# A change to a kernel

A Trainium2 kernel in raw Bass. Each change is traced through the code before it is run; then its result is given, and at the end why.

## The inputs

From the reference program:

~~~python
D_MODEL = 1024
BATCH = 1
SEQ = 256
DEPTH = 2
GRID_W = 64
CTX_LEN = 256
HEAD_DIM = 64
ATT_WIDTH = D_MODEL // 2
ML_WIDTH = D_MODEL // 4
POOL_WIDTH = D_MODEL - ATT_WIDTH - ML_WIDTH
MIX_WIDTH = ATT_WIDTH + ML_WIDTH + POOL_WIDTH
ATT_HEADS = ATT_WIDTH // HEAD_DIM
ATT_KV_HEADS = ATT_HEADS // 4
KV_WIDTH = ATT_KV_HEADS * HEAD_DIM
ML_HEADS = ML_WIDTH // HEAD_DIM
POOL_WINDOWS = (2, 4, 8, 16)
POOL_GROUPS = len(POOL_WINDOWS)
POOL_GROUP_DIM = POOL_WIDTH // POOL_GROUPS
N_GATES = 4 * ML_HEADS
IN_SPLITS = (ATT_WIDTH, KV_WIDTH, KV_WIDTH, ML_WIDTH, ML_WIDTH, ML_WIDTH, ML_WIDTH, N_GATES, POOL_WIDTH)
IN_WIDTH = sum(IN_SPLITS)
IN_OFFSETS = tuple(int(o) for o in np.cumsum(IN_SPLITS)[:-1])
D_FF = -(-8 * D_MODEL // (3 * 256)) * 256
Q_BLOCK = 128
CHUNK = 128
ROPE_THETA = 10000.0
EPS = 1e-6
F32 = jnp.float32
DEPTH_2 = 1
NORM_EPS = 1e-6
D_FF_2 = 2816
ATTN_HEAD_DIM = 64
ATTN_HEADS_PER_GROUP = 4
ATTN_GROUPS = ((128, 1), (512, 4), (2048, 16))
def setup_inputs(seed=0):
    out = dict(first_inputs(seed))
    for name, value in second_inputs(seed + 1).items():
        if name != "x":
            out[name + "_2"] = value
    return out
def setup_inputs(seed=0):
    import zlib
    import numpy as np
    out = dict(_drawn_inputs(seed))
    spreads = {}
    factors = {'q_norm': 8.0,
     'k_norm': 8.0,
     'ml_norm': 7.679,
     'gate_bias_2': 4.885,
     'rwkv_w2_2': 8.0,
     'rwkv_a0_2': 4.299,
     'rwkv_a2_2': 4.651,
     'rwkv_k_k_2': 5.367,
     'rwkv_k_a_2': 3.812,
     'rwkv_ln_w_2': 4.188,
     'rwkv_ln_b_2': 8.0,
     'ffn2_norm_2': 3.095}
    for name, (base, spread) in spreads.items():
        noise = np.random.default_rng([zlib.crc32(name.encode()), seed]).standard_normal(out[name].shape)
        drawn = base * np.exp(spread * noise) if base else spread * noise
        out[name] = jnp.asarray(drawn.astype(out[name].dtype))
    for name, factor in factors.items():
        out[name] = (out[name] * factor).astype(out[name].dtype)
    return out
~~~

## The kernel

This version passes the check below. Parts that the changes do not touch are left out, as marked.

~~~python
from contextlib import ExitStack
import numpy as np
import concourse.bass as bass
from concourse import mybir
F32 = mybir.dt.float32
F32R = mybir.dt.float32r
ALU = mybir.AluOpType
ACT = mybir.ActivationFunctionType
AX = mybir.AxisListType.X
P = 128
D = 1024
KT = D // P
T = 256
TA = 2 * T
HD = 64
DEPTH = 2
FF = 2816
FT = FF // P
ADA_UNITS, ADA_COLS = 24, 256
ADA_FIRST = 2 * D // ADA_COLS
ADA_TILES = 2 * KT
# ... lines 22 to 28 left out
UNIT = 2048
TPU = UNIT // P
RING = 3
W_SLOTS = 3
# ... lines 33 to 83 left out
        lo, hi = np.maximum(t - w // 2, 0), np.minimum(t + w // 2, T)
# ... lines 85 to 141 left out
for _l in range(DEPTH):
# ... lines 143 to 154 left out
STEPS = 16
# ... lines 156 to 164 left out
    for tt, (lo, hi) in ((0, a), (1, a), (0, b), (1, b), (2, a), (3, a), (2, b), (3, b)):
# ... lines 166 to 169 left out
def fill_steps(l, n):
    rest = len(FILL[l]) - EARLY[l]
    return range(EARLY[l] + n * rest // STEPS, EARLY[l] + (n + 1) * rest // STEPS)
def step_of(l, x):
    return -1 if x < EARLY[l] else next(n for n in range(STEPS) if x in fill_steps(l, n))
def fill_last_step(l, phase, i):
    return max([step_of(l, x) for x, p in enumerate(FILL[l]) if p[:2] == (phase, i)], default=-1)
# ... lines 177 to 179 left out
UNITS, FIRST_OF_KIND = [], {}
_count = {"split": 0, "raw": 0}
def load_next(name, i):
    kind = KIND[name]
    if i == 0:
        FIRST_OF_KIND[name] = _count[kind]
    UNITS.append((name, i, COLUMNS[name][i], kind, _count[kind]))
    _count[kind] += 1
# ... lines 188 to 193 stand in the diff
for _i in range(ADA_FIRST):
    load_next("ada0", _i)
for _l in range(DEPTH):
    load_all(f"tma{_l}")
    for _i in range(FILL_FROM):
        load_next(f"fm{_l}", _i)
    for _n in range(-1, STEPS):
# ... lines 201 to 213 stand in the diff
        for _i in range(len(COLUMNS[f"down{_l}_{_x}"])):
            load_next(f"down{_l}_{_x}", _i)
            if _l == 0 and _i < 2:
                for _a in ada_at_tile(_t + _f - 2 + _i):
                    load_next("ada1", _a)
# ... lines 219 to 225 stand in the diff
def groups(name, n, banks, act, dve, at=None):
    FIRST_GROUP[name] = len(GROUPS)
    for x in range(n):
        bank = (GROUPS[-1][0] + GROUPS[-1][1]) % 4 if GROUPS else 0
        bank += -bank % banks
        GROUPS.append((bank % 4 if at is None else at[x % len(at)], banks, act, dve))
def ffn_groups(r):
    n = TA if r == 0 else T
    for x, f in enumerate(FFN_PARTS[r]):
# ... lines 235 to 237 left out
for _l in range(DEPTH):
    groups(f"tma{_l}", 1, 4, 1, 1)
    for _i, (_tile, _full) in enumerate(FM_ORDER[:FILL_FROM]):
        _banks = 2 * (TA if _full else tokens_of(_l)) // 512
        groups(f"fm{_l}_{_i}", 1, _banks, 1, 1)
    groups(f"fill{_l}", sum(p[-1] for p in FILL[_l]), 1, 1, 0, FILL_BANKS)
    groups(f"out{_l}", KT, 1, 0, 1)
    ffn_groups(_l)
ffn_groups(2)
for _i in range(6):
    groups(f"qk_{_i}", 1, 1, 1 - _i % 2, _i % 2)
# ... lines 249 to 265 left out
for _u in SPLIT_UNITS:
    _n, _i = UNITS[_u][:2]
# ... lines 268 to 279 left out
    elif _n[:2] == "fm":
        _l = int(_n[2])
        _end = max(fill_group(_l, x) for x, p in enumerate(FILL[_l]) if p[:2] == ("fm", _i))
    elif _n[:3] == "tmb":
        _l = int(_n[3])
        _end = fill_group(_l, len(FILL[_l]) - 1) if _i else None
    elif _n == "attn_up":
        _end = FIRST_GROUP[_n] + 3
    else:
        _end = FIRST_GROUP[_n] + _i
    if _end is None:
        _own += 1
    RELEASE.append(("unit", _own) if _end is None else ("group", _end + 1))
SLOT, HAD = [], []
_last = [None] * (W_SLOTS + 1)
for _s, _u in enumerate(SPLIT_UNITS):
    _n, _i = UNITS[_u][:2]
    _free = 2 if (_n[:2] == "fm" and _i >= FILL_FROM) or _n[:3] == "tmb" else W_SLOTS
    _slot = min(range(_free), key=lambda j: -1 if _last[j] is None else _last[j])
    if _n[:3] == "tma" or (_n[:2] == "fm" and _i < FILL_FROM):
        _slot = {"tma": (0, 1), "fm": (2, 0)}[_n[:-1]][_i]
    if _n in ("attn_up", "rwkv_out"):
        _slot = W_SLOTS if _n == "attn_up" else _i % W_SLOTS
# ... lines 303 to 305 left out
NORMS = [(0, TA), (0, TA), (0, TA), (T, T)] + [(T, T)] * 5
LATE = {4: 5, 7: 7}
# ... lines 308 to 313 stand in the diff
        self.eng, self.sem, self.n = eng, sem, 0
    def __call__(self, ins):
# ... lines 316 to 318 left out
def build(nc, dram, out):
    ctx = ExitStack()
    with ctx:
        def sb(name, *shape):
            return ctx.enter_context(nc.sbuf_tensor(name, [P, *shape], F32))
        def sem(name):
            return ctx.enter_context(nc.semaphore(name))
# ... lines 326 to 334 left out
        mod = [sb(f"mod{x}", 48, 2) for x in range(DEPTH)]
# ... lines 336 to 338 left out
        root_col = sb("root_col", 8)
# ... lines 340 to 375 left out
        ps = ctx.enter_context(nc.psum_tensor("ps", [P, 8, 512], F32))
        def K(name):
            at, n = CONST_AT[name]
            return const[:, at:at + n]
        def C(name, j=0, n=1, rows=slice(0, P)):
            at, _ = PAR_AT[name]
            return par[rows, at + j:at + j + n]
# ... lines 383 to 391 left out
        rstd = a(TA)
# ... lines 393 to 395 left out
        par_in, const_in, first_in, x_in, second_in, lora2_in = (sem(f"{x}_in") for x in ("par", "const", "first", "x", "second", "lora2"))
# ... lines 397 to 403 left out
        def link(ins):
            links["dve"](ins)
# ... lines 406 to 463 left out
        def dve_split(dve, upto):
            while split_upto["dve"] < min(upto, len(SPLIT_UNITS)):
                s = split_upto["dve"]
                u = SPLIT_UNITS[s]
                cols = UNITS[u][2]
                dve.wait_ge(w_high, s + 1)
                dve.tensor_tensor(slots[SLOT[s]][:, 1, 0:cols], ring[:, u % RING, 0:cols], slots[SLOT[s]][:, 0, 0:cols],
                                  ALU.subtract).then_inc(w_low, 1)
                split_upto["dve"] += 1
# ... lines 473 to 481 left out
        def weight_tile(pe, o, s, at, cols, high, low, first, final):
            pe.matmul(o, slots[SLOT[s]][:, 0, at:at + cols], high, start=first, stop=False)
            pe.matmul(o, slots[SLOT[s]][:, 0, at:at + cols], low, start=False, stop=False)
            return pe.matmul(o, slots[SLOT[s]][:, 1, at:at + cols], high, start=False, stop=final)
        def token_tile(pe, o, s, at, cols, high, low, first, final):
            pe.matmul(o, high, slots[SLOT[s]][:, 0, at:at + cols], start=first, stop=False)
            pe.matmul(o, high, slots[SLOT[s]][:, 1, at:at + cols], start=False, stop=False)
            return pe.matmul(o, low, slots[SLOT[s]][:, 0, at:at + cols], start=False, stop=final)
        def pe_residual(pe, phase, h, c0, n, kt, norm=None, order=None, first=0, late=None):
            s0, g0 = FIRST_OF_KIND[phase], FIRST_GROUP[phase]
            order = order or list(range(kt))
            for m in range(KT):
                bank = GROUPS[g0 + m][0] if first and m < 2 else pe_group(pe, g0 + m)
                for x, k in enumerate(order):
                    if first and m < 2 and x < kt - first:
                        continue
                    if late is not None and (m, k) == (0, late[0]):
                        pe.wait_ge(*late[1:])
                    t = m * kt + x
                    if t % TPU == 0:
                        pe_weights(pe, s0 + t // TPU)
                    mm = weight_tile(pe, ps[:, bank, 0:n], s0 + t // TPU, t % TPU * P, P, h[:, k, 0, c0:c0 + n],
                                     h[:, k, 1, c0:c0 + n], x == 0, x == kt - 1)
                    if x == kt - 1:
# ... lines 506 to 513 stand in the diff
            for m in range(KT):
                if m < KT - 1 or norm is None:
                    dve_split(dve, s0 + ((m + 1) * kt - 1) // TPU + 1 + AHEAD)
                bank = GROUPS[g0 + m][0]
                dve.wait_ge(group_done, g0 + m + 1)
                for lo, hi, s in gates(m):
                    x = xT[:, m, c0 + lo:c0 + hi]
                    if phase[:5] in ("down2", "down3"):
                        y = stage_buf[:, m % 2, 0:T]
                        link(dve.scalar_tensor_tensor(out=y, in0=ps[:, bank, lo:hi], scalar=s, in1=rstd[:, 0:T], op0=ALU.mult, op1=ALU.mult))
                        ins = dve.tensor_tensor(x, x, y, ALU.add)
                        continue
                    ins = dve.scalar_tensor_tensor(out=x, in0=ps[:, bank, lo:hi], scalar=s, in1=x, op0=ALU.mult, op1=ALU.add)
                ins.then_inc(dve_emptied, 1)
                if norm in LATE and m >= 1:
                    dve_late_low(dve, norm, m - 1)
# ... lines 530 to 536 stand in the diff
            for m in range(KT):
                if m < KT - 1 or norm is None:
                    act_split(act, s0 + ((m + 1) * kt - 1) // TPU + 1 + AHEAD)
# ... lines 540 to 545 stand in the diff
                        act.activation(h_lat[:, m, 0, :], xT[:, m, T:TA], ACT.Copy, scale=gain_of(norm, m)).then_inc(h_high, 1)
            if norm is not None:
                act_split(act, s0 + (KT * kt - 1) // TPU + 1 + AHEAD)
        norm_sq, norm_add, norm_sum, norm_rt, norm_x = (sem(f"norm_{x}") for x in ("sq", "add", "sum", "rt", "x"))
        h_high, h_low = sem("h_high"), sem("h_low")
        x_ready = sem("x_ready")
        def act_square(act, r, m):
            c0, n = NORMS[r]
# ... lines 554 to 566 left out
        def norm_width(r):
            return TA if r == 4 else NORMS[r][1]
        def pool_sums(pool, r):
            n = norm_width(r)
            for m in range(1, KT - 1):
# ... lines 572 to 574 left out
                pool.tensor_tensor(square[:, 0, 0:n], square[:, 0, 0:n], square[:, square_at(r, m), 0:n], ALU.add).then_inc(norm_add, 1)
        first_add = sem("first_add")
        def dve_first_sums(dve):
            for m in range(1, KT):
# ... lines 579 to 581 left out
                dve.tensor_tensor(square[:, 0, :], square[:, 0, :], square[:, square_at(0, m), :], ALU.add).then_inc(first_add, 1)
        def pe_first_sum(pe):
            pe.wait_ge(first_add, KT - 1)
            pe.matmul(ps[:, 5, :], K("ones"), square[:, 0, :], start=True, stop=True).then_inc(norm_sum, 1)
        norm_rc, norm_bc = sem("norm_rc"), sem("norm_bc")
        def pe_column_sums(pe, r):
            tiles = NORMS[r][1] // P
            pe.wait_ge(norm_add, ADDS * SUMS[r])
            for at in (0, square_at(r, KT - 1)):
                if at:
                    pe.wait_ge(norm_sq, KT * SUMS[r] + KT)
                for tt in range(tiles):
# ... lines 594 to 604 stand in the diff
                return
            n = norm_width(r)
            pe.wait_ge(norm_add, ADDS * SUMS[r])
            pe.matmul(ps[:, 5, 0:n], K("ones"), square[:, 0, 0:n], start=True, stop=False)
            pe.wait_ge(norm_sq, KT * SUMS[r] + KT)
            pe.matmul(ps[:, 5, 0:n], K("ones"), square[:, square_at(r, KT - 1), 0:n], start=False, stop=True).then_inc(norm_sum, 1)
        def act_root_ready(act):
            act.activation(eps_col[:, 2:3], eps_col[:, 0:1], ACT.Sqrt)
        def act_root(act, r):
            _, n = NORMS[r]
            act.wait_ge(norm_sum, SUMS_DONE[r])
            root, width = (root_col, n // P) if r in COLUMN_NORMS else (rstd, n)
            act.activation(root[:, 0:width], ps[:, 5, 0:width], ACT.Sqrt, bias=eps_col[:, 0:1]).then_inc(norm_rt, 1)
        def norm_pieces(r):
            return [(s * T, s * T + T) for s in range(NORMS[r][1] // T)]
        PIECES = [KT * len(norm_pieces(r)) for r in range(len(NORMS))]
        NORM_X = np.cumsum([0] + [0 if r in (4, 5, 7) else n for r, n in enumerate(PIECES)]).tolist()
        SPLIT_NORMS = (0, 1, 2, 3, 5, 6, 7)
# ... lines 623 to 639 stand in the diff
                h, shift = low
                for x, (lo, hi) in enumerate(norm_pieces(r)):
                    dve.wait_ge(h_high, H_DONE[r] + m * per + x + 1)
                    src, high, o = dst(m, lo, hi), h[:, m, 0, lo:hi], h[:, m, 1, lo:hi]
                    if shift is None:
                        ins = dve.tensor_tensor(o, src, high, ALU.subtract)
                    else:
                        ins = dve.scalar_tensor_tensor(out=o, in0=src, scalar=shift(m, x), in1=high, op0=ALU.add, op1=ALU.subtract)
                    ins.then_inc(h_low, 1)
            first = FIRST_OF_KIND[f"tma{r // 2}"] if r in (0, 2) else None
# ... lines 650 to 657 stand in the diff
                elif m >= 1 and low is not None and (first is None or m > 1):
                    low_part(m - 1)
                if first is not None and m == 2:
                    dve_split(dve, first + 2)
        def act_high(act, r, src, h, shift):
            for m in range(KT):
                for x, (lo, hi) in enumerate(norm_pieces(r)):
                    act.wait_ge(norm_x, NORM_X[r] + m * (NORMS[r][1] // T) + x + 1)
                    if shift is None:
                        ins = act.activation(h[:, m, 0, lo:hi], src(m, lo, hi), ACT.Copy)
                    else:
                        ins = act.activation(h[:, m, 0, lo:hi], src(m, lo, hi), ACT.Identity, bias=shift(m, x))
# ... lines 670 to 675 stand in the diff
            dve.tensor_tensor(late_gain[:, :], C("final_norm", 0, KT), C("ffn1_norm", 0, KT), ALU.mult)
            link(dve.tensor_scalar(late_root[:, :], C("final_norm", 0, KT), 1.0 / 32, None, ALU.mult))
        def dve_late_low(dve, norm, m):
            dve.wait_ge(h_high, H_DONE[LATE[norm]] + m + 1)
            dve.scalar_tensor_tensor(out=h_lat[:, m, 1, :], in0=xT[:, m, T:TA], scalar=gain_of(norm, m), in1=h_lat[:, m, 0, :],
                                     op0=ALU.mult, op1=ALU.subtract).then_inc(h_low, 1)
        late_v, late_rt, up_scaled = sem("late_v"), sem("late_rt"), sem("up_scaled")
        def act_late_root(act, norm):
            if norm == 4:
                act.wait_ge(norm_sum, SUMS_DONE[4])
                act.activation(rstd[:, T:TA], ps[:, 5, 0:T], ACT.Sqrt, bias=eps_col[:, 0:1])
                act.activation(square[:, 0, 0:T], ps[:, 5, 0:T], ACT.Identity, scale=EPS, bias=eps_col[:, 3:4]).then_inc(norm_rt, 1)
                act.wait_ge(late_v, 1)
                act.activation(rstd[:, 0:T], rstd[:, 0:T], ACT.Sqrt).then_inc(late_rt, 1)
            else:
                act_root(act, norm)
        def dve_late_root(dve, norm):
            dve.wait_ge(norm_rt, SUMS[norm] + 1)
            if norm == 4:
                dve.tensor_tensor(rstd[:, 0:T], ps[:, 5, T:TA], square[:, 0, 0:T], ALU.add).then_inc(late_v, 1)
                link(dve.reciprocal(rstd[:, T:TA], rstd[:, T:TA]))
                dve.wait_ge(late_rt, 1)
            link(dve.reciprocal(rstd[:, 0:T], rstd[:, 0:T]))
        def dve_late_x(dve, m):
            x = xT[:, m, T:TA]
            dve.scalar_tensor_tensor(out=x, in0=x, scalar=C("final_norm", m), in1=rstd[:, T:TA], op0=ALU.mult, op1=ALU.mult)
        def pe_h_tile(pe, r, k):
            pe.wait_ge(h_low, H_DONE[r] + (k + 1) * (NORMS[r][1] // T))
# ... lines 704 to 716 left out
        AHEAD = W_SLOTS - 1
        h_gated = sem("h_gated")
        def hidden_done(r, x, f):
            return sum(FT for y in range(r)) + sum(FFN_PARTS[r][:x]) + f
        def pe_ffn(pe, r, norm, next_norm):
            hidden, h, n, c0 = ffn_operands(r)
            for x, f in enumerate(FFN_PARTS[r]):
                up = f"up{r}_{x}"
                for i in range(f):
# ... lines 726 to 728 left out
                    if r == 0 and x == 0 and i == 0:
                        for k in range(KT):
                            pe_h_tile(pe, norm, k)
# ... lines 732 to 737 stand in the diff
                        pe_weights(pe, s + 1)
                        second = pe_group(pe, g + 1)
                        for k in range(KT):
                            pe_h_tile(pe, norm, k)
                            for y, b in ((0, bank), (1, second)):
                                weight_tile(pe, ps[:, b, 0:n], s + y, k * P, P, h[:, k, 0, :], h[:, k, 1, :], k == 0, k == KT - 1)
                    for half in range(2):
# ... lines 745 to 747 left out
                        for k in range(KT):
                            if r != 1 and x == 0 and i == 0 and half == 0:
                                pe_h_tile(pe, norm, k)
                            mm = weight_tile(pe, o, s, (half * KT + k) * P, P, h[:, k, 0, :], h[:, k, 1, :], k == 0, k == KT - 1)
                        if r >= 2 and i == 0 and half == 0:
                            pe_square_sums(pe, {2: 4, 3: 7}[r])
# ... lines 754 to 759 stand in the diff
                        for a in ada_at_tile(tile):
                            pe_ada_unit(pe, ADA_UNITS + a)
                if r == 0 and x == len(FFN_PARTS[0]) - 1:
                    pe_ada_fold(pe, ADA_UNITS + ADA_FIRST - 1)
# ... lines 764 to 770 left out
        def act_ffn(act, r, next_norm):
            _, _, n, c0 = ffn_operands(r)
            for x, f in enumerate(FFN_PARTS[r]):
                up = f"up{r}_{x}"
                for i in range(f):
                    g = FIRST_GROUP[up] + i
                    act_split(act, FIRST_OF_KIND[up] + i + 1 + AHEAD)
# ... lines 778 to 787 left out
                    if r == 0:
                        for a in ada_at_tile(hidden_done(0, x, i)):
                            take_ada(act, ADA_UNITS + a, 7)
                final = x == len(FFN_PARTS[r]) - 1
                act_residual(act, f"down{r}_{x}", c0, n, next_norm if final else None)
        def dve_ffn(dve, r, gates, next_norm):
            hidden, _, n, c0 = ffn_operands(r)
            for x, f in enumerate(FFN_PARTS[r]):
                up = f"up{r}_{x}"
                for i in range(f):
                    g = FIRST_GROUP[up] + i
                    dve_split(dve, FIRST_OF_KIND[up] + i + 1 + AHEAD)
# ... lines 800 to 802 left out
                    if r >= 2:
# ... lines 804 to 806 left out
                        dve.tensor_tensor(stage_buf[:, i % 2, T:TA], up_banks(g, n)[0], rstd[:, 0:T], ALU.mult).then_inc(up_scaled, 1)
# ... lines 808 to 814 left out
                dve_residual(dve, f"down{r}_{x}", c0, n, gates, next_norm if x == len(FFN_PARTS[r]) - 1 else None)
        cond_at = COMMON_N + ONE_N
# ... lines 817 to 822 stand in the diff
            for k in range(KT):
                g = k % 4
                mm = pe.matmul(ps[32 * g:32 * g + 32, bank, 0:ADA_COLS], cond[:, k, :], w[:, k * ADA_COLS:(k + 1) * ADA_COLS],
                               start=(k < 4), stop=(k >= 4), tile_position=(0, 32 * g), skip_group_check=True)
            mm.then_inc(raw_done, 1)
        def ada_row(x):
            return (stage_buf if x < ADA_UNITS else square)[:, x % 2, 0:ADA_COLS]
        def ada_fold(pe, x, i):
            for m in range(2):
                at = ADA_FOLD + 4 * i + 2 * m
                mm = pe.matmul(ps[:, 7, at:at + 2], ada_row(x)[:, m * P:(m + 1) * P], K("fold")[:, 0:2], start=True, stop=True)
            return mm
        def take_ada(act, x, bank):
            act.wait_ge(raw_done, x + 1)
            act.activation(ada_row(x), ps[:, bank, 0:ADA_COLS], ACT.Copy).then_inc(ada_rows, 1)
# ... lines 838 to 840 left out
        def pe_ada(pe):
            pe.wait_ge(cond_ready, 2)
            pe_warm(pe, 3)
            for x in range(ADA_FIRST + 1):
                if x < ADA_FIRST:
                    if x >= 2:
                        pe.wait_ge(ada_rows, x - 1)
                    ada_products(pe, x, 4 + 2 * (x % 2))
                if x == 0:
                    pe.wait_ge(const_in, 16)
                else:
                    pe.wait_ge(ada_rows, x)
                    mm = ada_fold(pe, x - 1, x - 1)
                    if x == ADA_FIRST:
                        mm.then_inc(ada_cols, 1)
                if x < ADA_FIRST - 1:
# ... lines 857 to 859 left out
        def act_ada(act):
            for x in range(ADA_FIRST):
# ... lines 862 to 868 left out
                    act_root(act, 0)
                take_ada(act, x, 4 + 2 * (x % 2))
# ... lines 871 to 877 stand in the diff
                pe_ada_fold(pe, x - 1)
            ada_products(pe, x, 7)
# ... lines 880 to 885 left out
        def pool_load(pool, n):
            pool.dma_start(p_ring[:, n % 2, :], dram["w_ada1"][ADA_FIRST + n // 2, :, n % 2 * UNIT // 2:(n % 2 + 1) * UNIT // 2])\
# ... lines 888 to 890 left out
        def pool_ada(pool):
            units = ADA_UNITS - ADA_FIRST
# ... lines 893 to 895 left out
            for n in range(2 * units):
# ... lines 897 to 901 left out
                c = cond[:, n % 2 * HALF:(n % 2 + 1) * HALF, 1:2].broadcast_to([P, HALF, ADA_COLS])
                half = w.rearrange("p (k c) -> p k c", k=HALF)
                plink(pool.tensor_tensor(half, half, c, ALU.mult))
                plink(pool.tensor_tensor(w[:, 0:2 * ADA_COLS], w[:, 0:2 * ADA_COLS], w[:, 2 * ADA_COLS:], ALU.add))
                if n % 2:
                    plink(pool.tensor_tensor(w[:, 0:ADA_COLS], w[:, 0:ADA_COLS], p_sum[:, x % 2, :], ALU.add))
                pool.tensor_tensor(p_sum[:, x % 2, :], w[:, 0:ADA_COLS], w[:, ADA_COLS:2 * ADA_COLS], ALU.add).then_inc(p_acc, 1)
# ... lines 909 to 911 left out
        def pe_ada_sums(pe, x):
            pe.wait_ge(p_acc, 2 * x + 2)
            for m in range(2):
                at = ADA_FOLD + 4 * (ADA_FIRST + x) + 2 * m + 1
                mm = pe.matmul(ps[:, 7, at:at + 1], p_sum[:, x % 2, m * P:(m + 1) * P], K("ones")[:, 0:1], start=True, stop=True)
            mm.then_inc(p_taken, 1)
        def act_copy(act):
            return lambda o, i: act.activation(o, i, ACT.Copy)
# ... lines 920 to 926 stand in the diff
            part, i, name = (1, 0, "norm_mix") if first else (4, 1, "norm_ffn")
# ... lines 928 to 933 stand in the diff
            _, n = unit_tokens(layer, FM_ORDER[i][1])
            bank = GROUPS[FIRST_GROUP[f"fm{layer}_{i}"]][0]
            return ps[:, bank + m, 0:n] if n == TA else ps[:, bank, m * n:(m + 1) * n]
        def pe_project(pe, layer):
            s0, g = FIRST_OF_KIND[f"tma{layer}"], FIRST_GROUP[f"tma{layer}"]
            bank = pe_group(pe, g)
            for k in range(KT):
                s = s0 + 2 * k // KT
# ... lines 942 to 951 left out
            for i, (tile, full) in enumerate(FM_ORDER[:FILL_FROM]):
# ... lines 953 to 987 left out
        def evacuate_project(eng, copy, mine, split, layer, me, gate_rows):
            s0, g = FIRST_OF_KIND[f"fm{layer}"], FIRST_GROUP[f"tma{layer}"]
# ... lines 990 to 1097 left out
        def act_qk_roots(act, layer):
            act.wait_ge(qk_ss, QK_SUMS[layer + 1])
            if layer == 0:
                act.wait_ge(ada_cols, 2)
# ... lines 1102 to 1109 left out
        def dve_qk_tile(dve, layer, step):
# ... lines 1111 to 1118 left out
            dve.tensor_tensor(a, a, t, ALU.add).then_inc(qk_r, 1)
        def dve_qk_scales(dve, layer):
# ... lines 1121 to 1124 left out
            dve.tensor_copy(key_rows, qk_scale[:, 4].rearrange("p t b -> p (t b)").unsqueeze(2).broadcast_to([P, 8, HD])).then_inc(qk_kb, 1)
# ... lines 1126 to 1337 left out
        def pe_mlstm(pe, layer):
# ... lines 1339 to 1349 left out
            def sums(h):
# ... lines 1351 to 1354 left out
                for d in range(2):
                    for tt in ml_tiles(layer):
                        src = list(ml_sources(tt, d))
# ... lines 1358 to 1367 left out
            for h in range(4):
                hh = 4 * layer + h
                b = 64 * (h % 2)
                for s in range(4):
# ... lines 1372 to 1381 left out
                    pe.matmul(o, k[high], q[low], start=False, stop=False)
                    pe.matmul(o, k[low], q[high], start=False, stop=True).then_inc(ml_s, 1)
# ... lines 1384 to 1402 stand in the diff
            pe_pool_mix(pe, layer)
        def pe_readout(pe, layer):
            pe.wait_ge(ml_hn, layer + 1)
            for tt in ml_tiles(layer):
                for f in range(2):
                    mm = pe.transpose(ps[:, f, tt * P:(tt + 1) * P],
                                      hsum[:, tt, 2 * f:2 * f + 2, :].rearrange("p h v -> p (h v)"), K("ident"))
            mm.then_inc(ml_hT, 1)
        def act_gate_rows(act, layer):
            if layer == 0:
                act.wait_ge(first_in, 16)
                act.activation(sel[0:36], K("sel")[0:36].rearrange("p (h c) -> p h c", h=4), ACT.Copy)
# ... lines 1415 to 1417 left out
        def act_mlstm(act, layer):
# ... lines 1419 to 1433 left out
            for h in range(4):
                for s in range(4):
# ... lines 1436 to 1438 left out
                        act.wait_ge(ml_z, m + 1)
                        act.activation(ebuf[:, s % 2, d, lo:hi], ebuf[:, s % 2, d, lo:hi], ACT.Exp).then_inc(ml_e, 1)
# ... lines 1441 to 1447 stand in the diff
                    if step >= 1:
                        act_fill(act, layer, step - 1)
                    act_split(act, fill_upto(layer, step))
# ... lines 1451 to 1458 stand in the diff
            act.wait_ge(ml_hsum, layer + 1)
            t0 = ml_tiles(layer)[0]
# ... lines 1461 to 1471 left out
        def pool_mlstm(pool, layer):
            c0, _ = unit_tokens(layer, False)
            for h in range(4):
                for s in range(4):
                    for d in range(2):
# ... lines 1477 to 1479 left out
                        if lo <= s * P < hi:
                            diag = ebuf[:, s % 2, d, s * P:(s + 1) * P]
                            pool.tensor_tensor(diag, diag, K(f"tri{d}"), ALU.mult).then_inc(ml_ez, 1)
        def dve_gate_rows(dve, layer):
# ... lines 1484 to 1506 left out
            dve.tensor_tensor(B, B, M, ALU.add).then_inc(ml_rows, 1)
            dve.wait_ge(ml_rows, layer + 1)
            dve.scalar_tensor_tensor(out=ml_neg[32:36], in0=M, scalar=-1.0, in1=ml_neg[0:4], op0=ALU.mult, op1=ALU.subtract)
        def dve_mlstm(dve, layer):
# ... lines 1511 to 1517 left out
            def log_weights(n):
                h, s = n // 4, n % 4
                for d in range(2):
                    lo, hi = ml_range(s, d, c0)
                    dve.wait_ge(ml_nbs, 2 * (4 * layer + h) + d + 1)
                    dve.tensor_scalar(ebuf[:, s % 2, d, lo:hi], nb[:, h % 2, d, lo:hi], cols[:, 0, d, s, h:h + 1], 0.0,
                                      ALU.add, ALU.min).then_inc(ml_z, 1)
# ... lines 1525 to 1570 left out
            dve.tensor_tensor(hsum[:, t0:4], hnum[:, 0, t0:4], hnum[:, 1, t0:4], ALU.add).then_inc(ml_hsum, 1)
# ... lines 1572 to 1581 left out
            if layer == 0:
                dve.wait_ge(ada_cols, 2)
# ... lines 1584 to 1637 left out
        def pe_qkv(pe):
            s0, g0 = FIRST_OF_KIND["qk"], FIRST_GROUP["qk"]
# ... lines 1640 to 1688 left out
        def pool_rope(pool):
            for i in range(6):
# ... lines 1691 to 1693 left out
                pool.tensor_tensor(two(s_cos[i % 2]), qkT[:, 2 * i:2 * i + 2, :],
                                   K("cos2").unsqueeze(1).broadcast_to([P, 2, T]), ALU.mult).then_inc(sr_cos, 1)
        def dve_rope(dve, i):
# ... lines 1697 to 1700 left out
            dve.tensor_tensor(qkT[:, 2 * i:2 * i + 2, :], two(s_cos[i % 2]), two(s_sin[i % 2]), ALU.add).then_inc(sr_out, 1)
# ... lines 1702 to 1743 left out
        def act_lora_in(act):
            act.wait_ge(dve_emptied, DVE_EMPTIED[FIRST_GROUP["rkv"] + RKV_ORDER.index(RL + 2)])
# ... lines 1746 to 1811 left out
        def dve_dilated(dve, step):
            if step < len(S_UNITS):
# ... lines 1814 to 1817 left out
                dve.tensor_tensor(s_masked[:, 0:w], s_scores(w), K(f"see{S_UNITS[step][0]}"), ALU.add).then_inc(s_max, 1)
# ... lines 1819 to 1849 left out
        def act_second(act):
            first = FIRST_OF_KIND["rkv"]
# ... lines 1852 to 1870 left out
        def dve_second(dve):
            first = FIRST_OF_KIND["rkv"]
# ... lines 1873 to 1941 left out
        def pe_lengths(pe, g):
# ... lines 1943 to 1946 left out
            pe.matmul(ps[:, 2, :], K("blockones"), flat(e_rn), start=True, stop=True).then_inc(rw_ss, 1)
# ... lines 1948 to 1957 left out
        def pe_bonus(pe, g):
            pe.wait_ge(rw_rk, g + 1)
            pe.wait_ge(rw_sig, 2 * g + 2)
            pe.matmul(ps[:, 2, :], K("blockones"), flat(e_rn), start=True, stop=True).then_inc(rw_bon, 1)
# ... lines 1962 to 2297 left out
        def dve_masks(dve, g):
# ... lines 2299 to 2313 left out
            dve.tensor_tensor(g_T[:, :, 1, :], g_T[:, :, 1, :], all8(K("eye64")), ALU.add).then_inc(rw_T0, 1)
        def dve_level(dve, g, l):
            for half in range(2):
# ... lines 2317 to 2322 left out
                dve.tensor_tensor(t, t, u, ALU.add).then_inc(rw_T, 1)
# ... lines 2324 to 2343 left out
        def dve_output_take(dve, g):
# ... lines 2345 to 2353 left out
            dve.tensor_tensor(g_y, g_y, g_small[:, 1, :].unsqueeze(2).broadcast_to([P, 8, HD]), ALU.add).then_inc(gn_c, 1)
        def dve_output_sums(dve, g):
            dve.wait_ge(gn_sq, g + 1)
            dve.tensor_reduce(g_small[:, 2, :], g_sq, AX, ALU.add).then_inc(gn_ss, 1)
        def dve_output_norm(dve, g):
            dve.wait_ge(gn_rt, g + 1)
            link(dve.reciprocal(g_small[:, 3, :], g_small[:, 3, :]))
            dve.tensor_tensor(g_y, g_y, g_small[:, 3, :].unsqueeze(2).broadcast_to([P, 8, HD]), ALU.mult).then_inc(gn_n, 1)
# ... lines 2362 to 2459 left out
        mg_sum, mg_high, mg_low = (sem(f"mg_{x}") for x in ("sum", "high", "low"))
# ... lines 2461 to 2489 left out
        def pe_rwkv_out(pe):
            s0, g0 = FIRST_OF_KIND["rwkv_out"], FIRST_GROUP["rwkv_out"]
# ... lines 2492 to 2520 left out
        def dve_merge(dve):
            dve_attn_up(dve, 2)
            dve_attn_up(dve, 3)
            for i in range(4):
# ... lines 2525 to 2529 left out
                dve.tensor_tensor(y, y, ya[:, 2 * i:2 * i + 2, :], ALU.add).then_inc(mg_sum, 1)
# ... lines 2531 to 2567 left out
        def _(act):
            links["act"] = Chain(act, chains["act"])
            act.wait_ge(par_in, 16)
            act.activation(cond[:, :, 0:2], C("cond", 0, 16).rearrange("p (k s) -> p k s", s=2), ACT.Silu).then_inc(cond_ready, 1)
# ... lines 2572 to 2598 left out
            act_residual(act, "w_o", T, T, norm=7)
# ... lines 2600 to 2602 left out
        def _(dve):
# ... lines 2604 to 2609 left out
            for layer in range(DEPTH):
                c0, n = unit_tokens(layer, False)
                def before(layer=layer):
# ... lines 2613 to 2619 stand in the diff
                evacuate_project(dve, dve_copy(dve), dve_emptied, dve_split, layer, 1, dve_gate_rows)
                dve_mlstm(dve, layer)
                dve_attention(dve, layer)
# ... lines 2623 to 2628 stand in the diff
                    dve_late_gains(dve)
                dve_ffn(dve, layer, gate_of(layer, 5), 2 * layer + 2)
            dve_ffn(dve, 2, half, 6)
            dve_norm(dve, 6, h2_tile, plain("mix_norm"), (h_mix, None))
            evacuate_qkv(dve, dve_copy(dve), dve_emptied, dve_split, 1, dve_rope)
# ... lines 2634 to 2656 left out
        def _(sp):
# ... lines 2658 to 2669 left out
            for m in range(0, KT, 4):
                sp.wait_ge(norm_x, NORM_X[8] + m + 4)
# ... lines 2672 to 2763 left out
~~~

## The check

Each version is built for the chip and then run in the instruction-level simulator with its race detector on. The run must end, and the outputs must be finite and agree with the reference within bounds. A version can fail by a data race, a semaphore race, a deadlock, NaN or inf, wrong values, a read of memory that it has not written, or a refusal by the build. The simulator fills memory that was never written with NaN and refuses most reads of bytes that still belong to an earlier tile. The race detector takes semaphore waits and drains, with what follows from them, as order. Queue order serves between TensorE's matmuls and transposes, except in the row-tile case below; on another engine it does not order a compute instruction's write after an earlier compute instruction's read, whatever the distance. It also counts as data races, when nothing orders them, two engines on one PSUM bank and 32-partition quadrant, reads included; two matmuls from different row tiles of one tiling mode into one bank and quadrant; and two Pool instructions in which different Q7 cores both read or both write the same 16 partitions, the cores being counted from each operand's start partition. A wait on an engine's compute instruction covers its earlier compute instructions. Most reads of SBUF or PSUM bytes last written under another tensor's name are refused, padding included.

## Change 1, to the kernel above

~~~diff
--- before.py
+++ after.py
@@ -188,6 +188,7 @@
 def load_all(name):
     for i in range(len(COLUMNS[name])):
         load_next(name, i)
+ADA_STEPS = 13
 ADA_TILES_1 = 20
 def ada_at_tile(t):
     return range(min(ADA_FIRST, t * ADA_FIRST // ADA_TILES_1), min(ADA_FIRST, (t + 1) * ADA_FIRST // ADA_TILES_1))
@@ -201,13 +202,16 @@
         for _x, (_p, _i) in enumerate(FILL_UNITS):
             if fill_split_step(_l, _x) == _n:
                 load_next(f"{_p}{_l}", _i)
-        if _l == 0 and _n >= 0:
+        if _l == 0 and 0 <= _n < ADA_STEPS:
             load_next("ada0", ADA_FIRST + _n)
     load_all(f"out{_l}")
     _t = 0
     for _x, _f in enumerate(FFN_PARTS[_l]):
         for _i in range(_f):
             load_next(f"up{_l}_{_x}", _i)
+            if (_l, _x, _i) == (0, 0, 1):
+                for _a in range(ADA_FIRST + ADA_STEPS, ADA_UNITS):
+                    load_next("ada0", _a)
             if _l == 0:
                 for _a in ada_at_tile(_t + _i - 2) if _i >= 2 else []:
                     load_next("ada1", _a)
@@ -219,7 +223,6 @@
         _t += _f
 for _n, _, _ in PHASES[[n for n, _, _ in PHASES].index("up2_0"):]:
     load_all(_n)
-assert ADA_UNITS - ADA_FIRST == STEPS
 SPLIT_UNITS = [u for u, x in enumerate(UNITS) if x[3] == "split"]
 RAW_UNITS = [u for u, x in enumerate(UNITS) if x[3] == "raw"]
 GROUPS, FIRST_GROUP = [], {}
@@ -308,6 +311,7 @@
 SUMS = [0, 1, 2, 3, 4, None, 5, 6, 7]
 ADDS = KT - 2
 COLUMN_NORMS = [1, 2, 3, 6, 8]
+SPREAD = [sum(NORMS[x][1] // T for x in COLUMN_NORMS if x < r) for r in range(len(NORMS))]
 SUMS_DONE = [sum(x is not None for x in SUMS[:r + 1]) for r in range(len(SUMS))]
 class Chain:
     def __init__(self, eng, sem):
@@ -506,8 +510,13 @@
                         mm.then_inc(group_done, 1)
                     elif t % TPU == TPU - 1:
                         mm.then_inc(unit_done, 1)
+            if norm == 1:
+                ada_products(pe, ADA_GAP, ADA_GAP_BANKS[0])
             if norm is not None and norm not in LATE:
                 pe_square_sums(pe, norm)
+            if norm == 1:
+                for x, b in list(enumerate(ADA_GAP_BANKS))[1:]:
+                    ada_products(pe, ADA_GAP + x, b)
         def dve_residual(dve, phase, c0, n, gates, norm=None):
             s0, g0 = FIRST_OF_KIND[phase], FIRST_GROUP[phase]
             kt = FFN_PARTS[int(phase[4])][int(phase[6])] if phase[:4] == "down" else KT
@@ -530,7 +539,7 @@
             if norm in LATE:
                 dve_late_low(dve, norm, KT - 1)
             if norm is not None:
-                dve_split(dve, s0 + (KT * kt - 1) // TPU + 1 + AHEAD)
+                dve_split(dve, s0 + (KT * kt - 1) // TPU + 1 + AHEAD - (norm == 2))
         def act_residual(act, phase, c0, n, norm=None):
             s0, g0 = FIRST_OF_KIND[phase], FIRST_GROUP[phase]
             kt = FFN_PARTS[int(phase[4])][int(phase[6])] if phase[:4] == "down" else KT
@@ -540,6 +549,8 @@
                 if norm is not None:
                     if m == KT - 1 and norm not in LATE:
                         act_root_ready(act)
+                    if m == KT - 1 and norm == 1:
+                        take_ada(act, ADA_GAP, ADA_GAP_BANKS[0])
                     act.wait_ge(dve_emptied, DVE_EMPTIED[g0 + m])
                     act_square(act, norm, m)
                     if norm in LATE:
@@ -594,11 +605,14 @@
                     mm = pe.matmul(ps[:, 5, tt:tt + 1], square[:, at, tt * P:(tt + 1) * P], K("ones")[:, 0:1],
                                    start=(at == 0 and tt == 0), stop=(at > 0), skip_group_check=True)
             mm.then_inc(norm_sum, 1)
+            if r == 1:
+                pe_ada_fold(pe, ADA_GAP)
             pe.wait_ge(norm_rc, COLUMN_NORMS.index(r) + 1)
             for tt in range(tiles):
-                mm = pe.matmul(ps[:, 4, tt * P:(tt + 1) * P], root_col[:, tt:tt + 1].broadcast_to([P, P]), K("ident"),
+                mm = pe.matmul(ps[:, 4 + tt // 2, tt * P:(tt + 1) * P], root_col[:, tt:tt + 1].broadcast_to([P, P]), K("ident"),
                                start=True, stop=True)
-            mm.then_inc(norm_bc, 1)
+                if tt % 2:
+                    mm.then_inc(norm_bc, 1)
         def pe_square_sums(pe, r):
             if r in COLUMN_NORMS:
                 pe_column_sums(pe, r)
@@ -623,17 +637,14 @@
         H_DONE = {r: sum(PIECES[x] for x in SPLIT_NORMS if x < r) for r in SPLIT_NORMS}
         def dve_norm(dve, r, dst, scale, low=None, before=None):
             c0, n = NORMS[r]
-            if r == 2:
-                before()
             dve.wait_ge(norm_rt, SUMS[r] + 1)
             if r in COLUMN_NORMS:
-                roots = ps[:, 4, :]
+                roots = [ps[:, 4 + lo // T, lo:hi] for lo, hi in norm_pieces(r)]
                 dve.reciprocal(root_col[:, 0:n // P], root_col[:, 0:n // P]).then_inc(norm_rc, 1)
-                dve.wait_ge(norm_bc, COLUMN_NORMS.index(r) + 1)
             else:
-                roots = rstd
+                roots = [rstd[:, lo:hi] for lo, hi in norm_pieces(r)]
                 link(dve.reciprocal(rstd[:, 0:n], rstd[:, 0:n]))
-            if before is not None and r != 2:
+            if before is not None:
                 before()
             per = n // T
             def low_part(m):
@@ -650,8 +661,10 @@
             for m in range(KT + 1):
                 if m < KT:
                     for x, (lo, hi) in enumerate(norm_pieces(r)):
+                        if m == 0 and r in COLUMN_NORMS:
+                            dve.wait_ge(norm_bc, SPREAD[r] + x + 1)
                         dve.scalar_tensor_tensor(out=dst(m, lo, hi), in0=xT[:, m, c0 + lo:c0 + hi], scalar=scale(m, x),
-                                                 in1=roots[:, lo:hi], op0=ALU.mult, op1=ALU.mult).then_inc(norm_x, 1)
+                                                 in1=roots[x], op0=ALU.mult, op1=ALU.mult).then_inc(norm_x, 1)
                 if first is not None and m == 0:
                     dve_split(dve, first + 1)
                     low_part(0)
@@ -670,6 +683,8 @@
                     ins.then_inc(h_high, 1)
                 if r == 0 and m == 0:
                     act_split(act, FIRST_OF_KIND["tma0"] + 2)
+                if r == 1 and 1 <= m + 1 < len(ADA_GAP_BANKS):
+                    take_ada(act, ADA_GAP + m + 1, ADA_GAP_BANKS[m + 1])
         def gain_of(norm, m):
             return late_gain[:, m:m + 1] if norm == 4 else C("ffn2_norm", m)
         def dve_late_gains(dve):
@@ -732,6 +747,10 @@
                             for half in range(2):
                                 mm = weight_tile(pe, ps[:, bank + half, 0:n], s, (half * KT + k) * P, P, h[:, k, 0, :], h[:, k, 1, :],
                                                  k == 0, k == KT - 1)
+                            if k == KT // 2:
+                                pe.wait_ge(ada_rows, ADA_UNITS)
+                                for a in range(1, len(ADA_GAP_BANKS)):
+                                    pe_ada_fold(pe, ADA_GAP + a)
                         mm.then_inc(group_done, 1)
                         continue
                     if r == 1 and i == 0:
@@ -754,6 +773,8 @@
                     mm.then_inc(group_done, 1)
                     if r == 0:
                         tile = hidden_done(0, x, i)
+                        if tile == 1:
+                            pe.wait_ge(last_gates, 1)
                         if 1 <= tile <= ADA_UNITS - ADA_FIRST:
                             pe.wait_ge(ada_rows, ADA_UNITS + max(ada_at_tile(tile - 1).stop, 0))
                             pe_ada_sums(pe, tile - 1)
@@ -817,6 +838,8 @@
         cond = const[:, cond_at:cond_at + COND_N].rearrange("p (k c) -> p k c", c=32)
         cond_ready, ada_rows, ada_cols = (sem(f"ada_{x}") for x in ("cond", "rows", "cols"))
         ADA_FOLD = 256
+        ADA_GAP = ADA_FIRST + ADA_STEPS
+        ADA_GAP_BANKS = (7, 6, 7)
         FIRST_SUM = 5
         def ada_products(pe, x, bank):
             w = raw_unit(pe, x)
@@ -871,7 +894,7 @@
         def pe_ada_fold(pe, x):
             pe.wait_ge(ada_rows, x + 1)
             mm = ada_fold(pe, x, x % ADA_UNITS)
-            if x in (ADA_UNITS - 1, ADA_UNITS + ADA_FIRST - 1):
+            if x in (ADA_GAP - 1, ADA_UNITS - 1, ADA_UNITS + ADA_FIRST - 1):
                 mm.then_inc(ada_cols, 1)
         def pe_ada_unit(pe, x):
             if x > ADA_UNITS:
@@ -920,7 +943,7 @@
         def dve_copy(dve):
             return lambda o, i: dve.tensor_copy(o, i)
         def dve_mod(dve, layer, first):
-            lo, hi = (0, ADA_TILES) if first else (ADA_TILES, 48)
+            lo, hi = (0, ADA_TILES) if first else (ADA_TILES, 48 if layer else 2 * ADA_GAP)
             at = ADA_FOLD
             link(dve.tensor_tensor(mod[layer][:, lo:hi, :], ps[:, 7, at + 2 * lo:at + 2 * hi].rearrange("p (m s) -> p m s", s=2),
                                    C(f"b_ada{layer}", lo, hi - lo).unsqueeze(2).broadcast_to([P, hi - lo, 2]), ALU.add))
@@ -928,6 +951,13 @@
             link(dve.scalar_tensor_tensor(out=scl[layer][:, i], in0=mod[layer][:, part * KT:(part + 1) * KT, :], scalar=1.0,
                                           in1=C(f"{name}{layer}", 0, 8).unsqueeze(2).broadcast_to([P, KT, 2]),
                                           op0=ALU.add, op1=ALU.mult))
+        last_gates = sem("last_gates")
+        def dve_last_gates(dve):
+            lo, n = 2 * ADA_GAP, 48 - 2 * ADA_GAP
+            dve.wait_ge(ada_cols, 3)
+            dve.tensor_tensor(mod[0][:, lo:, :], ps[:, 7, ADA_FOLD + 2 * lo:ADA_FOLD + 96].rearrange("p (m s) -> p m s", s=2),
+                                   C("b_ada0", lo, n).unsqueeze(2).broadcast_to([P, n, 2]), ALU.add).then_inc(last_gates, 1)
+            dve.wait_ge(last_gates, 1)
         def unit_tokens(layer, full):
             return (0, TA) if full or layer < DEPTH - 1 else (T, T)
         def fm_out(layer, i, m):
@@ -1384,19 +1414,17 @@
                     if s in (1, 2) and h < 3:
                         running_max(h + 1, s - 1)
                     step = 4 * h + s
-                    if layer == 0 and step:
+                    if layer == 0 and 1 <= step <= ADA_STEPS:
                         pe_ada_fold(pe, ADA_FIRST + step - 1)
                     pe_qk_sums_of(pe, layer, step)
                     if step in QK_STEPS:
                         pe_qk_tile(pe, layer, step)
-                    if layer == 0:
+                    if layer == 0 and step < ADA_STEPS:
                         ada_products(pe, ADA_FIRST + step, 7)
                     if s == 0 and h >= 1:
                         sums(h - 1)
                     for x in fill_steps(layer, step):
                         pe_fill(pe, layer, x)
-            if layer == 0:
-                pe_ada_fold(pe, ADA_UNITS - 1)
             sums(3)
             pe_pool_means(pe, layer)
             pe_key_scales(pe, layer)
@@ -1441,7 +1469,7 @@
                     if (h, s) == (2, 0):
                         act_second_heads(act, layer)
                     step = 4 * h + s
-                    if layer == 0 and step >= 1:
+                    if layer == 0 and 1 <= step <= ADA_STEPS:
                         take_ada(act, ADA_FIRST + step - 1, 7)
                     if s in (1, 2) and h < 3:
                         take_running_max(h + 1, s - 1)
@@ -1451,8 +1479,6 @@
             act.wait_ge(act_emptied, ACT_EMPTIED[max(fill_group(layer, x) for x, p in enumerate(FILL[layer])
                                                      if p[0] == "fm" and FM_ORDER[p[1]][0] == MO)])
             act.activation(proj[:, MO:MO + 2, c0:TA], proj[:, MO:MO + 2, c0:TA], ACT.Sigmoid).then_inc(ml_sig, 1)
-            if layer == 0:
-                take_ada(act, ADA_UNITS - 1, 7)
             act_fill(act, layer, STEPS - 1)
             act_qk_roots(act, layer)
             act.wait_ge(ml_h, 4 * layer + 4)
@@ -2613,7 +2639,7 @@
                     if layer == 0:
                         dve.wait_ge(ada_cols, 1)
                     else:
-                        dve.wait_ge(ada_cols, 3)
+                        dve.wait_ge(ada_cols, 4)
                         dve_mod(dve, 1, False)
                     dve_mod(dve, layer, True)
                 dve_norm(dve, 2 * layer, scaled_in, scale_of(layer, 0, True), (h_in, shift_of(layer, 0, True)), before)
@@ -2623,6 +2649,7 @@
                 dve_residual(dve, f"out{layer}", c0, n, gate_of(layer, 2))
                 if layer == 0:
                     dve_norm(dve, 1, scaled_both, scale_of(0, 1, True), (h_both, shift_of(0, 3, True)))
+                    dve_last_gates(dve)
                 else:
                     dve_norm(dve, 3, scaled_lat, scale_of(1, 1, False), (h_lat, shift_of(1, 3, False)))
                 if layer == DEPTH - 1:
~~~

### Trace

1. Hunks in order.
 - `ADA_STEPS = 13`. Raw loads of ada0 units 8..20 stay in the mLSTM steps. Units 21..23 are loaded after `up0_0` unit 1. An assert is removed.
 - `SPREAD`: running count of `norm_bc` increments.
 - `pe_residual`, norm 1: products of 21 (bank 7) before the square sums, 22 (bank 6) and 23 (bank 7) after them.
 - `dve_residual`: one split fewer ahead for norm 2.
 - `act_residual`: `take_ada(21)` at m = 7.
 - `pe_column_sums`: fold 21; the spread goes to banks 4 and 5, with an increment per pair.
 - `dve_norm`: `before` moved, `roots` per piece, waits per piece.
 - `act_high`: takes 22 and 23.
 - `pe_ffn`: folds 22 and 23, wait on `last_gates`.
 - `pe_ada_fold`, `dve_mod`, `dve_last_gates`: `ada_cols` now counts 1, 2, 3, 4; mod columns are split at 42.
 - mLSTM on PE and ACT: 13 steps, tail take and fold removed. Layer 1 waits for `ada_cols` 4.

2. Load order and ring. Does a raw unit sit behind a split that is never issued? RING is 3. out0 has 64 tiles / 16 = 4 units. Raw 21, 22, 23 follow `up0_0` 0 and 1, so they reuse the slots of out0 unit 3, up 0 and up 1. At m = 6 both splitters ask for `s0 + (7*8-1)//16 + 1 + 2` = s0 + 6, which is four out units plus up 0 and up 1. Those splits precede the gap on ACT and DVE. The following unit, up 2, needs raw 21 consumed; it is split only in `act_ffn`/`dve_ffn` at i = 0, after the gap. No cycle shows. Consumption runs 20, 21, 22, 23, 24, matching the raw index and `raw_done`.

3. mLSTM steps. Products `8 + step` for step 0..12 give 8..20. Take and fold run at step 1..13, giving 8..20. Fold 20 meets `x in (ADA_GAP - 1, ...)`, since ADA_GAP = 21, and brings `ada_cols` to 2. The waits for 2 in `act_qk_roots` and in the DVE code are thus met at step 13, earlier than before. Could they have covered PE bank-7 writes in steps 14 and 15? No ada product or fold remains in those steps, and `act_qk_roots` still waits `qk_ss` for the sums. The banks of the qk sums are in lines left out, so nothing printed makes this a conflict.

4. Unit 21. ACT at m = 7 waits `raw_done` 22, then squares m = 7. PE issues products 21 straight after the last out matmul, before its wait on `norm_sq`. So ACT's wait is served and no circle arises. Among the earlier users of bank 7 are the qk work and `dve_mod(0, False)`; DVE makes that read before `dve_residual`. PE reaches products 21 only after out groups that wait for `dve_emptied` on their reused banks, so the read is ordered before it. `pe_ada_fold(21)` waits `ada_rows` 22, which is the end of ACT's bank-7 read.

5. Units 22 and 23. PE writes bank 6, then bank 7, after fold 21. The row buffers are `stage_buf[:, x % 2]`: 21 in half 1, 22 in half 0, 23 in half 1. Does take 23 overwrite half 1 while fold 21 reads it? Take 23 waits `raw_done` 24, from a PE matmul issued after fold 21, and a wait on an engine's compute instruction covers its earlier compute instructions. Take 22 reads bank 6 while products 23 write bank 7, which are different banks. Folds 22 and 23 write bank 7 only after `pe.wait_ge(ada_rows, ADA_UNITS)` = 24, so after take 23. ACT takes both after m = 0 and m = 1 of `act_high`. PE's wait stands after k = 4, which needs only DVE and ACT progress that does not depend on it. Closed.

6. `stage_buf` afterwards. If FFN code reuses halves 0 and 1 (lines left out), its i = 0 use follows `group_done`, which a matmul after folds 22 and 23 increments. The fold reads are covered.

7. Spread. For r = 1: tt 0 and 1 go to bank 4 columns 0..255, tt 2 and 3 to bank 5 columns 256..511. `ps[:, 4 + lo // T, lo:hi]` gives bank 4 at 0:256 and bank 5 at 256:512, which matches. Increments at tt 1 and 3 give two for TA and one for T. `SPREAD` for norms 1, 2, 3, 6, 8 is 0, 2, 4, 5, 6, so the waits are 1,2 / 3,4 / 5 / 6 / 7. DVE may read bank 4 while PE writes bank 5: different banks, which the Trainium skill's PSUM page reports as running clean. Bank 5 earlier held the sums; ACT's read of them precedes `norm_rt`, then DVE's `norm_rc`, then PE. `start=True` clears bits only, and those sums are finished.

8. Who next writes bank 5 while DVE still reads it in m = 7? After norm 1 come products 22 in bank 6, up and down groups in banks 0..3, bank 7 work, and norm 2 sums. After norm 2, the tma group accumulates all k, so it needs h tiles that DVE made after its bank-5 reads. Ordered.

9. `before` for r = 2. It now runs after the reciprocal and before the first scaled write. `dve_mod` chains its scale writes with `link`, and ACT reads the shifts after `norm_x`. The wait for 4: fold 7 gives 1, fold 20 gives 2, fold 23 gives 3, fold 31 gives 4 at the end of the last up part. PE passes it before norm 2's column sums, so DVE's wait can be met. The sums through `pe_ada_sums` run at tiles 1..16, before fold 31.

10. Split for norm 2. The reduced count asks for tma1 unit 0 at the end; `dve_split(first + 1)` at m = 0 is then satisfied and `first + 2` at m = 2 covers unit 1. ACT splits both earlier, so `w_high` is available.

11. Last gates. lo = 42, n = 6: `ps[:, 7, 340:352]` is 12 columns, seen as 6 by 2. Folds 21..23 write 340..351, and `dve_mod` reads 288..339, filled by folds 8..20. Every byte has a writer. One PSUM tensor input and SBUF bias suit DVE. Part 5 is columns 40..47, read by `dve_ffn` on DVE after `dve.wait_ge(last_gates, 1)`. ACT's shift part 3 is 24..31, disjoint from 42..47.

12. Next bank-7 write by PE after fold 23: tile 0 skips through `continue`; tile 1 waits `last_gates` 1 before `pe_ada_sums(0)`, which writes columns 289 and 291. The ada1 units start at tile 2, since `ada_at_tile(0)` and `(1)` are empty. DVE's read of bank 7 thus ends before any later PE write. DVE reaches `dve_last_gates` after finishing norm 1, and PE's fold 23 needs nothing later from DVE.

13. Weighing. The riskiest new access is DVE's read of `ps[:, 7, 340:352]` beside PE's later bank-7 sums; `pe.wait_ge(last_gates, 1)` closes it. The residue is the earlier `ada_cols` 2, whose unseen neighbours give no printed fault. The forecast is that the version passes.

Verdict before the run: it passes the check (chance of passing: 82 in 100).

### Result

The version passed the check. It also gave the right result on a Trainium2 chip.

## Why change 1 passed

A near version failed with a data race:

~~~text
PsumBankConflict: PSUM bank conflict (core 0): DVE READ(ps) and the earlier PE WRITE(ps) both use PSUM bank 4, partitions 0-31, and nothing orders them: the earlier instruction is PE instruction #1348 and engine DVE is only synchronized with PE instructions through #1346.
Prior Instruction I-1706 :  PE Matmult out=[dt.float32@ps_set+2432:[[4096, 128], [1, 128]]] in=[dt.float32@const_set:[[4104, 128], [1, 128]], dt.float32@root_col_set+3:[[8, 128], [0, 128]]] start_tensor_calc=True stop_tensor_calc=True tile_size=(128, 128) tile_position=(0, 0)  update:S[norm_bc]++1
[cut]
~~~

From that version to this one (the hunks that bear on the fault; 3 others are left out):

~~~diff
--- before.py
+++ after.py
@@ -610,5 +610,5 @@
             pe.wait_ge(norm_rc, COLUMN_NORMS.index(r) + 1)
             for tt in range(tiles):
-                mm = pe.matmul(ps[:, 4, tt * P:(tt + 1) * P], root_col[:, tt:tt + 1].broadcast_to([P, P]), K("ident"),
+                mm = pe.matmul(ps[:, 4 + tt // 2, tt * P:(tt + 1) * P], root_col[:, tt:tt + 1].broadcast_to([P, P]), K("ident"),
                                start=True, stop=True)
                 if tt % 2:
@@ -640,8 +640,8 @@
             dve.wait_ge(norm_rt, SUMS[r] + 1)
             if r in COLUMN_NORMS:
-                roots = ps[:, 4, :]
+                roots = [ps[:, 4 + lo // T, lo:hi] for lo, hi in norm_pieces(r)]
                 dve.reciprocal(root_col[:, 0:n // P], root_col[:, 0:n // P]).then_inc(norm_rc, 1)
             else:
-                roots = rstd
+                roots = [rstd[:, lo:hi] for lo, hi in norm_pieces(r)]
                 link(dve.reciprocal(rstd[:, 0:n], rstd[:, 0:n]))
             if before is not None:
@@ -665,5 +665,5 @@
                             dve.wait_ge(norm_bc, SPREAD[r] + x + 1)
                         dve.scalar_tensor_tensor(out=dst(m, lo, hi), in0=xT[:, m, c0 + lo:c0 + hi], scalar=scale(m, x),
-                                                 in1=roots[:, lo:hi], op0=ALU.mult, op1=ALU.mult).then_inc(norm_x, 1)
+                                                 in1=roots[x], op0=ALU.mult, op1=ALU.mult).then_inc(norm_x, 1)
                 if first is not None and m == 0:
                     dve_split(dve, first + 1)
~~~

The change lets DVE start on the first half of a norm while PE is still spreading the second half. `if tt % 2:` raises `norm_bc` after tiles 1 and 3, and DVE waits only for `SPREAD[r] + x + 1`. That holds because `ps[:, 4 + tt // 2, tt * P:(tt + 1) * P]` puts tiles 0 and 1 in bank 4 and tiles 2 and 3 in bank 5. The reads match, through `ps[:, 4 + lo // T, lo:hi]`.

The near version had the same early wait but wrote all four tiles to `ps[:, 4, ...]`. Its message pins the write: offset 2432 is 4 * 512 + 384, and the operand is `root_col_set+3`, so this is tile 3, #1348. DVE was synchronized only through #1346, two PE instructions earlier, which is likely tile 1. The DVE read is not named; likely it is the first piece's `scalar_tensor_tensor`, with `norm_pieces` 0:256, of norm 1 or 2, the only column norms with four tiles.

The columns are disjoint, yet the rule goes by bank and 32-partition quadrant. The check states it, and the Trainium skill's PSUM page says different columns of one bank and quadrant still collide. Before change 1 the spread also used bank 4 alone; one increment after the last tile, awaited before any read, protected it.

The trace in hindsight. The forecast was right. Step 7 decided it: it put the tile pairs in banks 4 and 5, matched the reads, and recounted the waits as 1,2 / 3,4 / 5 / 6 / 7, which hold. It closes exactly the conflict that the near version shows. Step 13 called DVE's bank-7 read the riskiest; its `last_gates` wait does order it, but the conflict demonstrated by a run lay in the spread. Step 3's qk-sum banks, step 4's place of `dve_mod(0, False)` and `pe_group`, and step 6's use of `stage_buf` rested on left-out lines. The pass settles these for the check.

To carry over. When one completion signal for several PSUM writes is split so that a reader on another engine can start early, check that each early-read piece has a bank and quadrant apart from the writes still to come; disjoint columns are not enough.
